# A change to a kernel

A Trainium2 kernel in raw Bass. Each change is traced through the code before it is run; then its result is given, and at the end why.

## The inputs

From the reference program:

~~~python
D_MODEL = 1024
BATCH = 1
SEQ = 512
DEPTH = 2
RG_WIDTH = D_MODEL // 2
RG_BLOCKS = 8
RG_BLOCK = RG_WIDTH // RG_BLOCKS
CONV_WIDTH = 4
RG_C = 8.0
GLA_HEADS = 4
GLA_VDIM = D_MODEL // 2
GLA_KDIM = GLA_VDIM // 2
GLA_HK = GLA_KDIM // GLA_HEADS
GLA_HV = GLA_VDIM // GLA_HEADS
GLA_LOWRANK = 16
GLA_GATE_TAU = 16.0
GLA_CHUNK = 64
EVEN_IN = 2 * RG_WIDTH + 2 * GLA_KDIM + 2 * GLA_VDIM + GLA_LOWRANK
MIX_WIDTH = RG_WIDTH + GLA_VDIM
FOX_HEADS = 16
FOX_HD = D_MODEL // FOX_HEADS
FOX_BLOCK = 128
ODD_IN = 4 * D_MODEL + FOX_HEADS
D_FF = 4 * D_MODEL
N_EVEN = (DEPTH + 1) // 2
N_ODD = DEPTH // 2
ALPHA = (2 * DEPTH) ** 0.25
BETA = (8 * DEPTH) ** -0.25
LN_EPS = 1e-5
RMS_EPS = 1e-6
HEAD_DIM = 64
ATTN_SCALE = HEAD_DIM ** -0.5
ROPE_THETA = 10000.0
Q_BLOCK = 128
NEG_INF = -1e30
NORM_EPS = 1e-6
A_HEADS = D_MODEL // (4 * HEAD_DIM)
A_KV_HEADS = max(1, A_HEADS // 2)
A_WINDOW = 128
B_HEADS = D_MODEL // (4 * HEAD_DIM)
B_KV_HEADS = 1
CMP_STRIDE = 16
SLC_LEN = 64
def setup_inputs(seed=0):
    out = dict(first_inputs(seed))
    for name, value in second_inputs(seed + 1).items():
        if name != "x":
            out[name + "_2"] = value
    return out
def setup_inputs(seed=0):
    import zlib
    import numpy as np
    out = dict(_drawn_inputs(seed))
    spreads = {}
    factors = {'ev_conv_b': 3.51,
     'ev_rg_ba': 54.325,
     'ev_rg_bx': 37.568,
     'ev_gla_w_up': 3.088,
     'ev_gla_b_up': 8.0,
     'ev_gla_norm_g': 6.621,
     'od_b_f': 37.488,
     'od_q_norm_g': 8.0,
     'od_k_norm_g': 8.0,
     'mlp_b1': 3.945,
     'mlp_b2': 2.772,
     'ada_b_2': 3.769,
     'attn_sinks_2': 8.0,
     'cmp_k_w1_2': 4.316,
     'cmp_k_w2_2': 4.387,
     'cmp_pe_k_2': 8.0,
     'cmp_pe_v_2': 8.0,
     'gdn_norm_2': 2.7}
    for name, (base, spread) in spreads.items():
        noise = np.random.default_rng([zlib.crc32(name.encode()), seed]).standard_normal(out[name].shape)
        drawn = base * np.exp(spread * noise) if base else spread * noise
        out[name] = jnp.asarray(drawn.astype(out[name].dtype))
    for name, factor in factors.items():
        out[name] = (out[name] * factor).astype(out[name].dtype)
    return out
~~~

## The kernel

This version passes the check below. Parts that the changes do not touch are left out, as marked.

~~~python
import collections
import numpy as np
import concourse.bass as bass
from concourse import mybir
from concourse.alu_op_type import AluOpType as ALU
P = 128
D = 1024
T = 512
KT = D // P
NTB = T // P
RING = 4
NSPLIT = 3
# ... lines 13 to 28 left out
N_CMP = T // 16 - 1
GH = 4
# ... lines 31 to 35 left out
        self.at, self.n = {}, 0
        for name, width in items:
            self.at[name] = (self.n, width)
            self.n += width
CONST = Columns([("ident", 128), ("ones", 128), ("mean", 128), ("mean4", 128), ("one64", 128), ("mean64", 128), ("tri", 128),
# ... lines 41 to 104 left out
    pk, pn = -k % D, -n % P
# ... lines 106 to 114 left out
        part = w[a:a + per].transpose(1, 0, 2).reshape(P, -1)
# ... lines 116 to 120 left out
        panels = panels_of(np.asarray(w))
        per = len(panels) // len(keys)
        assert per * len(keys) == len(panels), keys
        for n, key in enumerate(keys):
# ... lines 125 to 133 left out
        for half in range(2):
# ... lines 135 to 158 left out
    for half in range(2):
# ... lines 160 to 182 left out
    for key in panel_keys():
# ... lines 184 to 209 left out
def panel_keys():
    def with_ada(panels, a, b):
        out, n = [], len(panels)
        for i, key in enumerate(panels):
# ... lines 214 to 218 left out
        for half in range(2):
# ... lines 220 to 235 left out
    keys = []
    for n in range(4):
        keys += [("ada", 2 * n), ("ada", 2 * n + 8), ("ada", 2 * n + 1), ("ada", 2 * n + 9), ("xr", n)]
    keys += [("q", 0), ("rg",), ("zl",), ("q", 1), ("k", 0), ("k", 1)]
# ... lines 240 to 247 stand in the diff
    return keys
# ... lines 249 to 256 left out
    def step(self, name, by=1):
        sem = self.sem(name)
        self.value[name] += by
        return sem, by
    def mark(self, name, *event, by=1):
        sem = self.sem(name)
        self.value[name] += by
        self.also(name, *event)
        return sem, by
    def also(self, name, *event):
        assert event not in self.made, event
        self.made[event] = (name, self.value[name])
    def last(self, name):
        return self.sem(name), self.value[name]
    def at(self, *event):
        if not self.table:
            return self.sem("unknown"), 1
        name, value = self.table[event]
        return self.sem(name), value
def build(nc, io, table):
    ev = Ledger(nc, table)
    at, mark, step, last = ev.at, ev.mark, ev.step, ev.last
    v, s, g, pe, sp = nc.vector, nc.scalar, nc.gpsimd, nc.tensor, nc.sync
    B = [nc.alloc_psum_tensor(f"bank{k}", [P, 512], F32) for k in range(8)]
    KEYS = panel_keys()
    PANELS = {}
    for n, key in enumerate(KEYS):
# ... lines 284 to 289 left out
    U = sb("work", [P, KT, T])
    UHI = sb_alias("in_high", nc.sbuf_base, [P, KT, T], F32R)
    ULO = sb("in_low", [P, KT, T], F32R)
    U2 = sb_alias("work_2", nc.sbuf_base, [P, KT, T], F32)
    M = sb("mixer_out", [P, KT, T])
    H = sb("hidden", [P, 32, T])
    HSPLIT = sb_alias("hidden_split", nc.sbuf_base, [P, 2, HALF, T], F32R)
    ring = sb("weight_ring", [P, RING, KT * P])
    WHI = sb("weights_high", [P, NSPLIT, KT * P], F32R)
    W2HI = sb_alias("work_3", nc.sbuf_base, [P, NSPLIT, KT * P], F32)
    WLO = sb("weights_low", [P, NSPLIT, KT * P], F32R)
# ... lines 301 to 307 left out
    COL = sb("columns", [P, 256])
# ... lines 309 to 311 left out
    def const(name, rows=P):
        c, w = CONST.at[name]
        return C[0:rows, c:c + w]
# ... lines 315 to 321 left out
    ident, ones = const("ident"), const("ones")
# ... lines 323 to 328 left out
    blk = lambda b: slice(b * P, b * P + P)
    chunk = lambda c: slice(c * 64, c * 64 + 64)
    r4 = lambda ap: ap.rearrange("p (b c) -> p b c", b=NTB)
    over = lambda ap: ap.rearrange("p (a c) -> p a c", a=1).broadcast_to([P, 2 * NTB, 64])
    r8 = lambda ap: ap.rearrange("p (n c) -> p n c", n=2 * NTB)
    half = lambda z: slice(64 * z, 64 * z + 64)
# ... lines 335 to 337 left out
    u_split = lambda k: (UHI[:, k, :], ULO[:, k, :])
# ... lines 339 to 344 left out
    split_turn = {n: i for i, n in enumerate(split_panels)}
    ada_panels = {key[1]: n for n, key in enumerate(KEYS) if key[0] == "ada"}
    hyb_turn = lambda l: split_turn[PANELS[("hyb_out", l, 0)][0]]
    def ahead(key):
        turn = split_turn[PANELS[key][-1]]
        i = turn + NSPLIT - 1
        for l in range(L2):
            if turn < hyb_turn(l):
                i = min(i, hyb_turn(l))
        return split_panels[min(i, len(split_panels) - 1)] + 1
# ... lines 355 to 357 left out
    OG = [Q, Q + 1, K_, K_ + 1]
# ... lines 359 to 368 left out
    NF = H[0:FOX_H, 31, :]
# ... lines 370 to 375 stand in the diff
    tok = wide(AV, 3).rearrange("p (b c) -> p b c", b=NTB)
    av, vsw, sm = (tok[:, :, n * P:n * P + P] for n in range(3))
# ... lines 378 to 383 stand in the diff
    kcmp, vcmp = H[:, CMP, 0:N_CMP], H[0:N_CMP, CMP, 64:128]
# ... lines 385 to 387 left out
    UT, KDEC = 4, 8
    PMB, ATL, XM, XTM, PM, KBG, VBT, EG = range(8)
# ... lines 390 to 394 left out
    gw = lambda e, n: ulo(n) if e == 0 else U[:, n, :]
    ga = lambda h: (B[0], B[6])[h % 2]
    gb_ = lambda h: (B[1], B[7])[h % 2]
# ... lines 398 to 400 left out
    qk = lambda l, h: split_tile(l, 1, h)
    wt = lambda l, h: split_tile(l, 2, h)
    pk = lambda e, n: U2[:, n, 256 * e:256 * e + 256]
    pkb = lambda e, n, z, b: U2[half(z), n, 256 * e + 64 * b:256 * e + 64 * b + 64]
    level_pair = lambda k: M[:, 4 + k % 2, :]
    level_block = lambda e, k, z, b: M[half(z), 4 + k % 2, 256 * e + 64 * b:256 * e + 64 * b + 64]
    out64 = lambda bank, z, b: bank[half(z), 64 * b:64 * b + 64]
    lev = const("levels")
    heads = lambda n: ulo(n).rearrange("p (h e) -> p h e", h=GH)
    state = (heads(4), heads(6))
    v_new = (heads(5), heads(7))
    decay = glast.rearrange("p (h c) -> p h c", h=GH)
    def fox_items():
        items = []
        for hp in range(KT):
# ... lines 416 to 425 left out
        items = []
        add, mul, c0 = const("cmp_add"), const("cmp_mul"), CONST.at["band"][0]
        for hp in range(2):
# ... lines 429 to 438 left out
        for hp in range(2):
# ... lines 440 to 469 left out
    STEPS = {(1 + n // 2, n % 2): what for n, what in enumerate(delta_steps())}
# ... lines 471 to 476 left out
    B_of = lambda key: bank_of[key]
    def rope_raw(key):
        return H[:, BQ + key[2], :] if key[0] == "bq" else TMP[:, 0, 0:T]
    def hidden_ready(event, n, k, a=0):
        return (*event, a + n - 2) if k == 0 else (*event, a + n - 1) if k == n - 1 else None
    def tensor_program():
# ... lines 483 to 486 left out
        def gemm_bank(key):
            turns.append(key)
            bank_of[key] = B[len(turns) % 2]
            if len(turns) > 2:
                pe.wait_ge(*at("evicted", turns[-3]))
            return bank_of[key]
# ... lines 493 to 505 left out
        def gemm(key, x, ktiles=KT, ready=None):
            bank = gemm_bank(key)
            k = 0
            for n in PANELS[key]:
                z = split_turn[n] % NSPLIT
                pe.wait_ge(*at("low", n))
                for j in range(min(KT, ktiles - k)):
                    if ready is not None and ready(k) is not None:
                        pe.wait_ge(*at(*ready(k)))
                    cols = slice(j * P, j * P + P)
                    high, low = x(k)
                    pe.matmul(bank[:, :], WHI[:, z, cols], high, start=(k == 0), stop=False)
                    pe.matmul(bank[:, :], WHI[:, z, cols], low, start=False, stop=False)
                    ins = pe.matmul(bank[:, :], WLO[:, z, cols], high, start=False, stop=(k == ktiles - 1))
# ... lines 520 to 525 stand in the diff
                pe.wait_ge(*at("low", n))
            for k in range(KT + 2):
                between(k)
                for bank, n, j in zip(banks, used, (k, k - 2)):
# ... lines 530 to 533 left out
                    z, cols = split_turn[n] % NSPLIT, slice(j * P, j * P + P)
                    high, low = x(j)
                    pe.matmul(bank[:, :], WHI[:, z, cols], high, start=(j == 0), stop=False)
                    pe.matmul(bank[:, :], WHI[:, z, cols], low, start=False, stop=False)
                    ins = pe.matmul(bank[:, :], WLO[:, z, cols], high, start=False, stop=(j == KT - 1))
# ... lines 539 to 546 stand in the diff
                for j in range(i * per, min(KT, (i + 1) * per)):
                    cols = slice((j - i * per) * width, (j - i * per + 1) * width)
                    for b in range(NTB):
                        out = banks[b][:, 0:width]
                        pe.matmul(out, UHI[:, j, blk(b)], WHI[:, z, cols], start=(j == 0), stop=False)
                        pe.matmul(out, UHI[:, j, blk(b)], WLO[:, z, cols], start=False, stop=False)
                        ins = pe.matmul(out, ULO[:, j, blk(b)], WHI[:, z, cols], start=False, stop=(j == KT - 1))
                ins.then_inc(*mark("panels_used", "used", n))
            ev.also("panels_used", *event)
# ... lines 556 to 597 left out
        def project(key, i, ready, first=0):
# ... lines 599 to 706 left out
        def paired_attention(name, items, probs, turn_banks, slots, begin, fill, out_free):
            n = len(items) // 2
            for d in range(slots):
                if d < n:
                    begin(d)
# ... lines 712 to 730 stand in the diff
                    pair = [(items[i], PT[0:min(P, items[i]["width"]), i % 2, :]) for i in (2 * d - 4, 2 * d - 3)]
# ... lines 732 to 734 left out
                    for c in range(m):
                        for it, turned in pair:
                            ins = pe.matmul(it["out"], it["v"][c], turned[:, blk(c)], start=it["start"] and c == 0,
                                            stop=it["stop"] and c == m - 1, skip_group_check=True)
                    ins.then_inc(*mark("tensor_attention", *name, "product", d - 2))
                for z in range(2):
                    if z:
                        fill(d, 1)
                    if 1 <= d <= n:
                        i = 2 * d - 2 + z
                        w, bank = items[i]["width"], turn_banks[i % len(turn_banks)]
# ... lines 746 to 752 left out
        def fox():
            gemm(("fl",), u_split, ready=lambda k: ("norm_out", "ln", 1, k))
            gemm_tok(("fv", 0), 4, 2, 512, ("fv", 0), B[4:8])
            def norm(hp, z):
                bank = gemm_bank(("fnorm", hp, z))
# ... lines 758 to 780 stand in the diff
                    if d == 0:
# ... lines 782 to 903 left out
        def attention_and_delta(l):
            def begin(d):
                if d == 0:
                    pe.wait_ge(*at("cmp_done", l))
            def fill(d, part):
                if (d, part) in STEPS:
                    delta_step(l, *STEPS[d, part])
                for h in NORM_HEADS.get((d, part), ()):
                    pe.wait_ge(*at("gdn_square", l, 1))
                    ins = pe.matmul(norm_bank(h)[:, :], ones, U[:, 4 + h, :], start=True, stop=True)
                    ins.then_inc(*mark("tensor_gdn", "gdn_norm", l, h))
# ... lines 915 to 918 left out
        def delta_step(l, name, *which):
            if name == "rows":
# ... lines 921 to 927 stand in the diff
                            ins = pe.matmul(out64(gb_(h), z, NTB * n + b), c4(x)[:, b, h:h + 1].broadcast_to([P, 64]),
                                            ident[:, half(z)], start=True, stop=True)
                ins.then_inc(*mark("tensor_gdn", "gdn_rows", l, h))
            elif name == "tok":
# ... lines 932 to 934 left out
# ... lines 935 to 941 stand in the diff
                e = h % 2
                pe.wait_ge(*at("gdn_kbg", l, h))
                pe.wait_ge(*at("gdn_kdec", l, h))
# ... lines 945 to 950 left out
# ... lines 951 to 961 stand in the diff
                hs, k = which
                pe.wait_ge(*at("gdn_mask", l, hs, k))
                for h in hs:
# ... lines 965 to 987 stand in the diff
                    pe.wait_ge(*at("gdn_pc", l, h, 5))
                for turn_ in range(2):
# ... lines 990 to 994 left out
            elif name == "uw":
                hs, turn_ = which
                if turn_ == 0:
                    for h in hs:
                        pe.wait_ge(*at("gdn_xtm_k", l, h, 5))
# ... lines 1000 to 1045 stand in the diff
        gemm_pair([("even_out", 0), ("even_out", 1)], u_split, lambda k: ("even_low", k),
# ... lines 1047 to 1061 left out
    def vector_program():
# ... lines 1063 to 1075 left out
        def prepare(upto):
            nonlocal prepared
            while prepared < upto:
                n = prepared
                prepared += 1
                if KEYS[n][0] == "ada":
                    modulation(n, KEYS[n][1])
                elif n in split_turn:
                    low(n)
# ... lines 1085 to 1186 left out
        def norm_split(event, gain, shift, root, ready=None):
# ... lines 1188 to 1362 left out
        def paired_attention(name, items, probs, turn_banks, slots, bias, fill, end):
            n, sem = len(items) // 2, "vector_attention"
            for d in range(slots):
# ... lines 1366 to 1399 left out
                if 1 <= d <= n:
                    i = 2 * d - 1
                    w, bank = items[i]["width"], turn_banks[i % len(turn_banks)]
                    rows, cols = min(P, w), P * -(-w // P)
# ... lines 1404 to 1407 left out
        def fox():
# ... lines 1409 to 1411 left out
            softplus_neg(sem, H[0:FOX_H, 30, :], z, tmp, "fl")
# ... lines 1413 to 1416 left out
            def normed(hp, z):
                dst = fox_tile(hp, z)
                v.wait_ge(*at("fox_rms", hp, z))
                v.scalar_tensor_tensor(dst, dst, QG if z == 0 else vec1("fox_kg"), H[:, 9, :], ALU.mult,
# ... lines 1421 to 1431 stand in the diff
                v.wait_ge(*at("bias_landed", 2 * hp + e))
                v.tensor_tensor(part, part, const("causal"), ALU.add).then_inc(*step("vector_attention"))
                v.wait_ge(*last("vector_attention"))
# ... lines 1435 to 1444 stand in the diff
            def end(d):
                if d % 4 == 3:
                    hp = d // 4
                    v.wait_ge(*at("fox", "product", d))
# ... lines 1449 to 1510 left out
            softplus_neg(sem, gc, gcol, gl, ("gcol", l))
# ... lines 1512 to 1514 left out
                    *(mark(sem, "gcol", l) if b == NTB - 1 else step(sem)))
# ... lines 1516 to 1564 left out
            def fill(d, part):
                if d == 0:
                    delta_columns(l, part)
                if (d, part) in STEPS:
                    delta_step(l, *STEPS[d, part])
                if (d, part) == (HYB_SLOTS - 2, 0):
                    gated_half(l, 1)
                if d == HYB_SLOTS - 1:
                    for h in (2 * part, 2 * part + 1):
                        v.wait_ge(*at("gdn_rms", l, h))
                        v.tensor_tensor(M[:, 4 + h, :], M[:, 4 + h, :], ulo(4 + h), ALU.mult).then_inc(
                            *mark("vector_gdn", "gdn_mix", l, h))
                    for h in (2 * part, 2 * part + 1):
                        input_low(4 + h, M[:, 4 + h, :], ("hyb_high", l, 4 + h), ("hyb_low", l, 4 + h))
# ... lines 1579 to 1585 left out
        def delta_columns(l, part):
            sem = "vector_gdn"
            if part == 0:
# ... lines 1589 to 1593 left out
                v.scalar_tensor_tensor(crow, lnq, -0.5, gc, ALU.mult, ALU.add).then_inc(*step(sem))
                v.wait_ge(*last(sem))
                v.scalar_tensor_tensor(ngc, lnk, -0.5, gc, ALU.mult, ALU.subtract).then_inc(*step(sem))
                v.wait_ge(*last(sem))
                v.tensor_tensor(gle, gl, ngc, ALU.add).then_inc(*mark(sem, "gdn_exponents", l))
            else:
# ... lines 1600 to 1605 stand in the diff
            def level(hs, k):
# ... lines 1607 to 1613 stand in the diff
            if name == "rows":
# ... lines 1615 to 1623 left out
            elif name == "tok":
                h, = which
                e = h % 2
# ... lines 1627 to 1633 stand in the diff
                v.wait_ge(*at("gdn_kk", l, h))
                v.tensor_tensor(pk(e, ATL), ga(h)[:, 0:256], pk(e, PMB), ALU.mult).then_inc(*step(sem))
                if e == 0:
                    inner(e, h)
                else:
# ... lines 1639 to 1647 stand in the diff
            elif name == "p":
# ... lines 1649 to 1663 left out
            elif name == "last":
                v.wait_ge(*at("gdn_last", l, which[0]))
                for e, h in enumerate(which[0]):
                    v.tensor_tensor(pk(e, XTM), pk(e, XTM), gb_(h)[:, 0:256], ALU.subtract).then_inc(
                        *mark(sem, "gdn_xtm_k", l, h, 5))
            elif name == "uw":
                if which == ((2, 3), 1):
                    v.wait_ge(*at("gdn_w", l, (2, 3)))
# ... lines 1672 to 1681 stand in the diff
                                    ALU.mult).then_inc(*step(sem))
# ... lines 1683 to 1686 left out
            elif name == "kv":
                c, = which
# ... lines 1689 to 1696 stand in the diff
        scales = V1[:, c0:c0 + 96].rearrange("p (s x) -> p s x", x=24)[:, :, 8:24]
        v.tensor_scalar(scales, scales, 1.0, None, ALU.add).then_inc(*step("modulations"))
        scales = V1[:, c0 + 96:c0 + 192].rearrange("p (s x) -> p s x", x=24)[:, :, 8:16]
        v.tensor_scalar(scales, scales, 1.0, None, ALU.add).then_inc(*step("modulations"))
# ... lines 1701 to 1727 left out
    def scalar_program():
# ... lines 1729 to 1735 left out
        def prepare(upto):
            nonlocal prepared
            while prepared < upto:
                n = prepared
                prepared += 1
                if n in split_turn:
                    high(n)
        def evict(key, dst, func=ACT.Copy, view=lambda z: z, **kw):
# ... lines 1744 to 1763 left out
        def inv_sqrt(sem, bank, eps, out, event, scale=1.0, key=None):
# ... lines 1765 to 1926 left out
            def root(h):
                s.wait_ge(*at("gla_norm", h))
                inv_sqrt(sem, B[2 + h], 1e-6, H[:, IT + h, :], ("gla_rms", h), scale=1.0 / P)
# ... lines 1930 to 1967 left out
        def fox():
# ... lines 1969 to 1973 left out
            softplus(sem, z, tmp, "fl")
            evict_blocks(("fv", 0), ("fv", 0, 3), B[4:8], lambda b: H[:, 12 + 2 * b, :], 512, ("fv_out", 0))
            def raw(hp, z):
                key, tile = ("fk" if z else "fq", hp), fox_tile(hp, z)
                evict(key, tile)
                s.wait_ge(*at("evicted", key))
                s.activation(H[:, 8 + 2 * z, :], tile, ACT.Square).then_inc(*mark(sem, "fox_square", hp, z))
            def root(hp, z):
                s.wait_ge(*at("fox_mean", hp, z))
                if z:
                    s.wait_ge(*at("fox_q", hp))
                elif hp:
                    s.wait_ge(*at("fox_k", hp - 1))
                inv_sqrt(sem, B_of(("fnorm", hp, z)), 1e-6, H[:, 9, :], ("fox_rms", hp, z), key=("fnorm", hp, z))
            def gate(hp):
                gt = fox_tile(hp, 2)
                if hp > 1:
                    s.wait_ge(*at("fox_mix", hp - 2))
                evict(("fg", hp), gt, ACT.Exp, scale=-1.0)
                s.wait_ge(*at("evicted", ("fg", hp)))
                s.activation(gt, gt, ACT.Ln, bias=1.0).then_inc(*step(sem))
# ... lines 1995 to 2016 stand in the diff
# ... lines 2017 to 2047 left out
                s.activation(H[64:P, high_, :], M[64:P, src, :], ACT.Copy).then_inc(*mark(sem, "swapped", l, event))
# ... lines 2049 to 2079 left out
            softplus(sem, gcol, gl, ("gcol", l))
# ... lines 2081 to 2152 left out
            def fill(d, part):
                if (d, part) == (0, 0):
                    s.wait_ge(*at("gdn_exponents", l))
                    s.activation(glast, B[7][:, 32:64], ACT.Exp).then_inc(*step("scalar_gdn"))
                    s.activation(brow, COL[:, 64:80], ACT.Exp, scale=0.5).then_inc(*step("scalar_gdn"))
                    s.activation(gle, gle, ACT.Exp).then_inc(*step("scalar_gdn"))
                    s.activation(bege, bege, ACT.Exp).then_inc(*mark("scalar_gdn", "gdn_exp", l))
                if (d, part) in STEPS:
                    delta_step(l, *STEPS[d, part])
                for h in NORM_HEADS.get((d, part), ()):
                    s.wait_ge(*at("gdn_norm", l, h))
                    inv_sqrt("scalar_gdn", norm_bank(h), 1e-6, ulo(4 + h), ("gdn_rms", l, h), scale=1.0 / P)
                for h in {(HYB_SLOTS - 1, 0): (0, 1), (HYB_SLOTS - 1, 1): (2, 3)}.get((d, part), ()):
                    input_high(4 + h, M[:, 4 + h, :], ("gdn_mix", l, h), ("hyb_high", l, 4 + h))
# ... lines 2167 to 2172 left out
        def delta_step(l, name, *which):
            sem = "scalar_gdn"
            if name == "rows":
# ... lines 2176 to 2178 left out
                s.activation(gw(e, EG), ga(h)[:, :], ACT.Exp).then_inc(*mark(sem, "gdn_eg", l, h))
                s.wait_ge(*at("gdn_decay", l, h))
                s.activation(pk(e, PM), pk(e, PM), ACT.Exp).then_inc(*mark(sem, "gdn_pm", l, h))
            elif name == "tok":
# ... lines 2183 to 2194 stand in the diff
                    s.activation(pk(e, XM), ga(h)[:, 0:256], ACT.Copy).then_inc(*mark(sem, "gdn_xm", l, h, 1))
            elif name == "p":
                hs, k = which
                s.wait_ge(*at("gdn_p", l, hs, k))
                for e, h in enumerate(hs):
                    s.activation(pk(e, PM), gb_(h)[:, 0:256], ACT.Copy).then_inc(*mark(sem, "gdn_pc", l, h, k))
            elif name == "uw":
                hs, turn_ = which
                s.wait_ge(*at("gdn_w" if turn_ else "gdn_w_half", l, hs))
                for h in hs:
                    if turn_:
                        s.activation(wt(l, h), gb_(h)[:, :], ACT.Copy).then_inc(*mark(sem, "gdn_uw", l, h))
                    else:
                        s.activation(H[:, UT + h, :], ga(h)[:, :], ACT.Copy).then_inc(*step(sem))
# ... lines 2209 to 2211 left out
                    input_high(c - 1, M[:, c - 1, :], ("hyb_mix", l, c - 1), ("hyb_high", l, c - 1))
# ... lines 2213 to 2220 stand in the diff
                    s.activation(U[:, 4:8, cols], M[:, 4:8, cols], ACT.Square).then_inc(*mark(sem, "gdn_square", l, c // 4))
# ... lines 2222 to 2274 left out
        for n, key in enumerate(KEYS):
# ... lines 2276 to 2324 left out
~~~

## The check

Each version is built for the chip and then run in the instruction-level simulator with its race detector on. The run must end, and the outputs must be finite and agree with the reference within bounds. A version can fail by a data race, a semaphore race, a deadlock, NaN or inf, wrong values, a read of memory that it has not written, or a refusal by the build. The simulator fills memory that was never written with NaN and refuses most reads of bytes that still belong to an earlier tile.

## Change 1, to the kernel above

~~~diff
--- before.py
+++ after.py
@@ -240,8 +240,9 @@
     keys += with_ada([("v", n) for n in range(4)] + [(n, m) for n in ("yr", "gg") for m in range(4)], 16, 24)
     keys += with_ada([("even_out", m) for m in range(KT)], 24, 40)
     keys += with_ada(mlp(0), 40, 96)
-    keys += [("fl",)] + [("fv", 0, n) for n in range(4)] + [("fq", 0)] + [("fv", 1, n) for n in range(4)]
-    keys += [("fk", 0), ("fg", 0)] + [(n, hp) for hp in range(1, KT) for n in ("fq", "fk", "fg")]
+    keys += [("fl",)] + [("fv", 0, n) for n in range(4)] + [("fq", 0), ("fk", 0)] + [("fv", 1, n) for n in range(4)]
+    for hp in range(KT):
+        keys += [("fq", hp + 1), ("fk", hp + 1), ("fg", hp)] if hp < KT - 1 else [("fg", hp)]
     keys += [("fox_out", m) for m in range(KT)]
     keys += with_ada(mlp(1), 96, 160)
     keys += mixer(0) + with_ada(ffn(0), 160, 192) + mixer(1) + ffn(1)
@@ -370,6 +371,7 @@
     QG = COL[:, 80:81]
     fox_tile = lambda hp, z: H[:, 4 * (hp % 2) + z, :]
     fox_bias = lambda hd: H[:, 20 + hd % 4, :]
+    FOX_FILL = ((("fq", 0, 0, 7),), (("fq", 0, 7, 8), ("fk", 0, 0, 4)), (("fk", 0, 4, 8),), (("fg", -1, 0, 8),))
     FOX_PROBS = [PB[:, 0, :], PB[:, 1, :], PB[:, 2, :], H[:, 24, :]]
     AK, KC, VC, KSW, XK = 4, 5, 6, 7, 30
     AQ, BQ, BQR, AV, VSW, SM, CMP, KS2, KW2, AK2 = 16, 18, 20, 22, 23, 24, 25, 26, 27, 28
@@ -378,6 +380,10 @@
     SMC = COL[:, 128:256]
     beta, gcol, gc, gl, bege, gle, lnq, lnk = (SMC[:, z * 16:z * 16 + 16] for z in range(8))
     ngc, brow, crow = gc, gl, lnq
+    beta_s, bege_s, gle_s = gcol, lnk, COL[:, 64:80]
+    scan_kv = lambda h: (B[1], B[0])[h % 2][:, 256 + P * (h // 2):256 + P * (h // 2) + P]
+    scan_o = lambda c, h: B[6 + h % 2][:, P * (c % 2) + 64 * (h // 2):P * (c % 2) + 64 * (h // 2) + 64]
+    of_head = lambda h, ap, swapped: swapped if h % 2 else ap
     c4 = lambda ap: ap.rearrange("p (b h) -> p b h", b=NTB)
     xw = lambda ap: ap.rearrange("p (j n) -> p j n", j=16)
     hid = PT[:, 1, 0:4 * 32].rearrange("p (w m n) -> p w m n", w=2, m=2)
@@ -520,6 +526,22 @@
                     k += 1
                 ins.then_inc(*mark("panels_used", "used", n))
             ev.also("panels_used", "gemm", key)
+        def gemm_some(key, a, b):
+            bank = gemm_bank(key) if a == 0 else B_of(key)
+            n, = PANELS[key]
+            z = split_turn[n] % NSPLIT
+            if a == 0:
+                pe.wait_ge(*at("low", n))
+            for j in range(a, b):
+                cols = slice(j * P, j * P + P)
+                high, low = u_split(j)
+                pe.matmul(bank[:, :], WHI[:, z, cols], high, start=(j == 0), stop=False)
+                pe.matmul(bank[:, :], WHI[:, z, cols], low, start=False, stop=False)
+                ins = pe.matmul(bank[:, :], WLO[:, z, cols], high, start=False, stop=(j == KT - 1))
+            if b == KT:
+                ins.then_inc(*mark("panels_used", "used", n))
+                ev.also("panels_used", "gemm", key)
+            return ins
         def gemm_pair(keys, x, ready, between=lambda k: None):
             banks, used = [gemm_bank(key) for key in keys], [PANELS[key][0] for key in keys]
             for n in used:
@@ -539,8 +561,9 @@
                     if j == KT - 1:
                         ins.then_inc(*mark("panels_used", "used", n))
                         ev.also("panels_used", "gemm", keys[used.index(n)])
-        def gemm_tok(name, panels, per, width, event, banks):
+        def gemm_tok(name, panels, per, width, event, banks, between=lambda i: None):
             for i in range(panels):
+                between(i)
                 n, = PANELS[(*name, i)]
                 z = split_turn[n] % NSPLIT
                 pe.wait_ge(*at("low", n))
@@ -712,19 +735,13 @@
                     for z in range(2):
                         if d:
                             pe.wait_ge(*at(*name, "max", 2 * d - 2 + z))
-                    if items[2 * d]["width"] < 64:
-                        for z in range(2):
-                            it, w = items[2 * d + z], items[2 * d + z]["width"]
-                            pe.matmul(B[2 + z][0:64, 0:w], it["q"][:, 0:64], it["k"], start=True, stop=True)
-                        for z in range(2):
-                            it, w = items[2 * d + z], items[2 * d + z]["width"]
-                            pe.matmul(B[2 + z][64:P, 0:w], it["q"][:, 64:P], it["k"], start=True, stop=True).then_inc(
-                                *mark("tensor_attention", *name, "scores", 2 * d + z))
-                    else:
-                        for z in range(2):
-                            it, w = items[2 * d + z], items[2 * d + z]["width"]
-                            pe.matmul(B[2 + z][:, 0:w], it["q"], it["k"], start=True, stop=True).then_inc(
-                                *mark("tensor_attention", *name, "scores", 2 * d + z))
+                    for z in range(2):
+                        it, w = items[2 * d + z], items[2 * d + z]["width"]
+                        pe.matmul(B[2 + z][0:64, 0:w], it["q"][:, 0:64], it["k"], start=True, stop=True)
+                    for z in range(2):
+                        it, w = items[2 * d + z], items[2 * d + z]["width"]
+                        pe.matmul(B[2 + z][64:P, 0:w], it["q"][:, 64:P], it["k"], start=True, stop=True).then_inc(
+                            *mark("tensor_attention", *name, "scores", 2 * d + z))
                 fill(d, 0)
                 if 2 <= d <= n + 1:
                     out_free(d - 2)
@@ -758,23 +775,27 @@
                 pe.wait_ge(*at("fox_square", hp, z))
                 ins = pe.matmul(bank[:, :], const("mean64"), H[:, 8 + 2 * z, :], start=True, stop=True)
                 ins.then_inc(*mark("tensor_fox", "fox_mean", hp, z))
+            def first_norms(i):
+                if i == 2:
+                    norm(0, 0)
+                    norm(0, 1)
             gemm(("fq", 0), u_split)
+            gemm(("fk", 0), u_split)
             pe.wait_ge(*at("fv_out", 0, NTB - 1))
-            gemm_tok(("fv", 1), 4, 2, 512, ("fv", 1), B[4:8])
-            norm(0, 0)
-            gemm(("fk", 0), u_split)
-            gemm(("fg", 0), u_split)
-            norm(0, 1)
+            gemm_tok(("fv", 1), 4, 2, 512, ("fv", 1), B[4:8], first_norms)
             def begin(d):
                 if d % 4 == 0:
                     pe.wait_ge(*at("fox_k", d // 4))
             def fill(d, part):
                 hp, r = d // 4 + 1, d % 4
-                if hp >= KT:
-                    return
-                if part == 0 and r < 3:
-                    gemm((("fq", "fk", "fg")[r], hp), u_split)
-                if part == 1 and r in (1, 2):
+                if part == 0 and hp < KT:
+                    for name, of, a, b in FOX_FILL[r]:
+                        gemm_some((name, hp + of), a, b)
+                if part == 0 and hp == KT:
+                    ins = gemm_some(("fg", KT - 1), 2 * r, 2 * r + 2)
+                    if r < 3:
+                        ins.then_inc(*mark("tensor_fox", "fox_input_free", r))
+                if part == 1 and r in (1, 2) and hp < KT:
                     norm(hp, r - 1)
             def out_free(d):
                 if d % 4 == 0:
@@ -921,7 +942,9 @@
                 h, = which
                 pe.wait_ge(*(at("gdn_cols", l) if h < 2 else at("gdn_uw", l, h - 2)))
                 for b in range(NTB):
-                    pe.matmul(ga(h)[:, blk(b)], c4(crow)[:, b, h:h + 1].broadcast_to([P, P]), ident, start=True, stop=True)
+                    for y in range(2):
+                        pe.matmul(ga(h)[half(y), blk(b)], c4(crow)[:, b, h:h + 1].broadcast_to([P, 64]), ident,
+                                  start=True, stop=True)
                 for n, x in enumerate((brow, crow)):
                     for b in range(NTB):
                         for z in range(2):
@@ -935,7 +958,12 @@
                 pe.wait_ge(*at("gdn_pmb", l, h))
                 for bank, src in ((ga(h), 4 + h), (gb_(h), 8 + h)):
                     for b in range(NTB):
-                        ins = pe.transpose(bank[:, blk(b)], H[:, src, blk(b)], ident)
+                        if h % 2 == 0:
+                            ins = pe.transpose(bank[:, blk(b)], H[:, src, blk(b)], ident)
+                            continue
+                        for z in range(2):
+                            ins = pe.matmul(bank[half(1 - z), blk(b)], H[:, src, chunk(2 * b + z)], ident,
+                                            start=True, stop=True)
                 ins.then_inc(*mark("tensor_gdn", "gdn_tok", l, h))
             elif name == "kk":
                 h, = which
@@ -951,11 +979,10 @@
             elif name == "xt":
                 for h in which[0]:
                     pe.wait_ge(*at("gdn_xtm", l, h))
-                for turn_ in range(2):
-                    for b in range(NTB):
+                for b in range(NTB):
+                    for z in range(2):
                         for e, h in enumerate(which[0]):
-                            z = turn_ ^ e
-                            ins = pe.matmul(out64(ga(h), z, b), pkb(e, XTM, z, b), const("ident64")[half(z), :],
+                            ins = pe.matmul(out64(ga(h), z, b), pkb(e, XTM, z ^ e, b), const("ident64")[half(z ^ e), :],
                                             start=True, stop=True)
                 ins.then_inc(*mark("tensor_gdn", "gdn_xt", l, which[0]))
             elif name == "p":
@@ -965,23 +992,22 @@
                     pe.wait_ge(*at("gdn_xm", l, h, k))
                     if k > 1:
                         pe.wait_ge(*at("gdn_xtm_k", l, h, k - 1))
-                for turn_ in range(2):
-                    for b in range(NTB):
+                for b in range(NTB):
+                    for z in range(2):
                         for e, h in enumerate(hs):
-                            z = turn_ ^ e
-                            ins = pe.matmul(out64(gb_(h), z, b), level_block(e, k, z, b), pkb(e, XM, z, b),
+                            ins = pe.matmul(out64(gb_(h), z ^ e, b), level_block(e, k, z, b), pkb(e, XM, z, b),
                                             start=True, stop=True)
                 ins.then_inc(*mark("tensor_gdn", "gdn_p", l, hs, k))
             elif name == "q":
                 h, k = which
                 e = h % 2
                 pe.wait_ge(*at("gdn_pc", l, h, k))
-                for turn_ in range(2):
-                    for b in range(NTB):
-                        z = turn_
-                        pe.matmul(out64(ga(h), z, b), pkb(e, XTM, z, b), pkb(e, PM, z, b), start=True, stop=True)
-                        z = 1 - turn_
-                        ins = pe.matmul(out64(gb_(h), z, b), pkb(e, PM, z, b), pkb(e, XTM, z, b), start=True, stop=True)
+                order = [(z, b) for b in range(NTB) for z in range(2)] if e else [(z, b) for z in range(2) for b in range(NTB)]
+                for z, b in order:
+                    w = z ^ e
+                    pe.matmul(out64(ga(h), z, b), pkb(e, XTM, w, b), pkb(e, PM, w, b), start=True, stop=True)
+                    w = 1 - w
+                    ins = pe.matmul(out64(gb_(h), w, b), pkb(e, PM, w, b), pkb(e, XTM, w, b), start=True, stop=True)
                 ins.then_inc(*mark("tensor_gdn", "gdn_q", l, h, k))
             elif name == "last":
                 for h in which[0]:
@@ -1000,46 +1026,46 @@
                     for half_ in range(2):
                         for b in range(NTB):
                             for e, h in enumerate(hs):
-                                z = half_ ^ e
-                                pe.matmul(ga(h)[half(z), blk(b)], pkb(e, XTM, z, b), gw(e, VBT)[half(z), blk(b)],
+                                w = half_ ^ e
+                                pe.matmul(ga(half_)[half(w), blk(b)], pkb(e, XTM, w, b), gw(e, VBT)[half(w), blk(b)],
                                           start=True, stop=True)
                 else:
                     pe.wait_ge(*at("gdn_w_half", l, hs))
                 for b in range(NTB):
                     for y in range(2):
                         for e, h in enumerate(hs):
-                            z = turn_ ^ e
-                            ins = pe.matmul(gb_(h)[half(y), chunk(2 * b + z)], gw(e, KBG)[half(z), chunk(2 * b + y)],
-                                            pkb(e, XTM, z, b), start=True, stop=True)
+                            w = turn_ ^ e
+                            ins = pe.matmul(gb_(h)[half(y), chunk(2 * b + turn_)], gw(e, KBG)[half(w), chunk(2 * b + y)],
+                                            pkb(e, XTM, w, b), start=True, stop=True)
                 ins.then_inc(*mark("tensor_gdn", "gdn_w" if turn_ else "gdn_w_half", l, hs))
             elif name == "scan":
                 c, = which
-                o, ck, ST2, bo = 64 * (c % 2), chunk(c), state[c % 2], B[6 + c % 2]
+                ck, ST2 = chunk(c), state[c % 2]
                 pe.wait_ge(*at("scan_state", l, c))
                 if c == 0:
                     pe.wait_ge(*at("gdn_uw", l, 3))
                 for h in range(GH):
-                    ins = pe.matmul(B[0][o:o + 64, h * P:h * P + P], wt(l, h)[:, ck], ST2[:, h, :], start=True, stop=True)
+                    ins = pe.matmul(B[0][half(c % 2 ^ h % 2), blk(h // 2)], wt(l, h)[:, ck], ST2[:, h, :], start=True, stop=True)
                 ins.then_inc(*mark("tensor_gdn", "scan_w", l, c))
                 if c > 1:
                     pe.wait_ge(*at("scan_out", l, c - 2))
                 for h in range(GH):
                     for z in range(2):
-                        pe.matmul(bo[half(z), h * 64:h * 64 + 64], ST2[:, h, half(z)], H[:, h, ck], start=(h == 0),
+                        pe.matmul(scan_o(c, h)[half(z), :], ST2[:, h, half(z)], H[:, h, ck], start=(h < 2),
                                   stop=False, skip_group_check=True)
             elif name == "kv":
                 c, = which
-                b, o, ck, VN, bo = c // 2, 64 * (c % 2), chunk(c), v_new[c % 2], B[6 + c % 2]
+                b, VN = c // 2, v_new[c % 2]
+                pairs = [(h, c % 2 ^ h % 2, y) for m in range(2) for y in range(2) for h in (2 * m, 2 * m + 1)]
                 pe.wait_ge(*at("scan_vnew", l, c))
                 if c < 7:
-                    for h in range(GH):
-                        ins = pe.matmul(B[1][:, h * P:h * P + P], H[o:o + 64, KDEC + h, blk(b)], VN[o:o + 64, h, :],
+                    for h, w, y in pairs:
+                        ins = pe.matmul(scan_kv(h)[half(y), :], H[half(w), KDEC + h, chunk(2 * b + y)], VN[half(w), h // 2, :],
                                         start=True, stop=True)
                     ins.then_inc(*mark("tensor_gdn", "scan_kv", l, c))
-                for h in range(GH):
-                    for z in range(2):
-                        ins = pe.matmul(bo[half(z), h * 64:h * 64 + 64], VN[o:o + 64, h, half(z)],
-                                        qk(l, h)[o:o + 64, 64 * b:64 * b + 64], start=False, stop=True, skip_group_check=True)
+                for h, w, y in pairs:
+                    ins = pe.matmul(scan_o(c, h)[half(y), :], VN[half(w), h // 2, half(y)],
+                                    qk(l, h)[half(w), 64 * b:64 * b + 64], start=False, stop=True, skip_group_check=True)
                 ins.then_inc(*mark("tensor_gdn", "scan_o", l, c))
         pe.wait_ge(*at("loads"))
         even()
@@ -1421,11 +1447,11 @@
                                        ALU.mult).then_inc(*mark(sem, "fox_q" if z == 0 else "fox_k", hp))
             prepare(ahead(("fv", 0, 3)))
             prepare(ahead(("fq", 0)))
+            prepare(ahead(("fk", 0)))
+            prepare(ahead(("fv", 1, 1)))
+            normed(0, 0)
+            normed(0, 1)
             prepare(ahead(("fv", 1, 3)))
-            normed(0, 0)
-            prepare(ahead(("fk", 0)))
-            prepare(ahead(("fg", 0)))
-            normed(0, 1)
             def bias(i):
                 hp, b, e = i // 8, NTB - 1 - (i % 8) // 2, i % 2
                 part = fox_bias(2 * hp + e)[:, blk(b)]
@@ -1435,10 +1461,12 @@
             def fill(d, part):
                 hp, r = d // 4 + 1, d % 4
                 if hp < KT:
-                    if part == 0 and r < 3:
-                        prepare(ahead((("fq", "fk", "fg")[r], hp)))
+                    if part == 0 and r != 2:
+                        prepare(ahead((("fq", hp), ("fk", hp), None, ("fg", hp - 1))[r]))
                     if part == 1 and r in (1, 2):
                         normed(hp, r - 1)
+                elif part == 0 and r == 0:
+                    prepare(ahead(("fg", KT - 1)))
                 elif hp == KT and part == 1 and r < 3:
                     for k in (2 * r, 2 * r + 1):
                         input_low(k, M[:, k, :], ("fox_high", k), ("fox_low", k))
@@ -1600,6 +1628,11 @@
                 v.wait_ge(*at("gdn_exp", l))
                 v.tensor_tensor(bege, bege, beta, ALU.mult).then_inc(*step(sem))
                 v.tensor_tensor(brow, brow, beta, ALU.mult).then_inc(*mark(sem, "gdn_cols", l))
+                v.wait_ge(*last(sem))
+                for swapped, ap in ((beta_s, beta), (gle_s, gle), (bege_s, bege)):
+                    for z in range(2):
+                        ins = v.tensor_copy(swapped[half(1 - z), :], ap[half(z), :])
+                        ins.then_inc(*(mark(sem, "gdn_swapped", l) if swapped is bege_s and z else step(sem)))
         def delta_step(l, name, *which):
             sem = "vector_gdn"
             col = lambda a, h: c4(a)[:, :, h:h + 1].broadcast_to([P, NTB, P])
@@ -1607,7 +1640,12 @@
                 v.tensor_tensor(r8(level_pair(k)), r8(U2[:, ATL, :]), over(lev[:, k * 64:(k + 1) * 64]), ALU.mult).then_inc(
                     *mark(sem, "gdn_mask", l, hs, k))
             def inner(e, h):
-                v.tensor_tensor(qk(l, h)[:, 0:256], gb_(h)[:, 0:256], pk(e, PM), ALU.mult).then_inc(*step(sem))
+                if e == 0:
+                    v.tensor_tensor(qk(l, h)[:, 0:256], gb_(h)[:, 0:256], pk(e, PM), ALU.mult).then_inc(*step(sem))
+                    return
+                for z in range(2):
+                    v.tensor_tensor(qk(l, h)[half(1 - z), 0:256], gb_(h)[half(z), 0:256], pk(e, PM)[half(z), :],
+                                    ALU.mult).then_inc(*step(sem))
             def with_beta(e, h):
                 v.wait_ge(*at("gdn_pm", l, h))
                 v.tensor_tensor(pk(e, PMB), pk(e, PM), gb_(h)[:, 0:256], ALU.mult).then_inc(*mark(sem, "gdn_pmb", l, h))
@@ -1627,7 +1665,9 @@
                 if e == 0:
                     with_beta(1, h + 1)
                 v.wait_ge(*at("gdn_tok", l, h))
-                v.tensor_tensor(r4(gw(e, KBG)), r4(ga(h)[:, :]), col(bege, h), ALU.mult).then_inc(*mark(sem, "gdn_kbg", l, h))
+                v.wait_ge(*at("gdn_swapped", l))
+                v.tensor_tensor(r4(gw(e, KBG)), r4(ga(h)[:, :]), col(of_head(h, bege, bege_s), h), ALU.mult).then_inc(
+                    *mark(sem, "gdn_kbg", l, h))
             elif name == "kk":
                 h, = which
                 e = h % 2
@@ -1639,9 +1679,13 @@
                     v.wait_ge(*last(sem))
                     v.tensor_tensor(r8(U2[:, XM, :]), r8(U2[:, ATL, :]), over(lev[:, 0:64]), ALU.mult).then_inc(*step(sem))
                     v.wait_ge(*last(sem))
-                    v.tensor_tensor(r8(U2[:, XTM, :]), over(const("ident64")), r8(U2[:, XM, :]), ALU.subtract).then_inc(
-                        *mark(sem, "gdn_xtm", l, h))
-                    ev.also(sem, "gdn_xtm", l, h - 1)
+                    one = const("ident64").rearrange("p (a c) -> p a c", a=1)
+                    v.tensor_tensor(r4(pk(0, XTM)), one.broadcast_to([P, NTB, 64]), r4(pk(0, XM)), ALU.subtract).then_inc(
+                        *mark(sem, "gdn_xtm", l, h - 1))
+                    for z in range(2):
+                        ins = v.tensor_tensor(r4(pk(1, XTM))[half(1 - z), :, :], one[half(z), :, :].broadcast_to([64, NTB, 64]),
+                                              r4(pk(1, XM))[half(z), :, :], ALU.subtract)
+                        ins.then_inc(*(mark(sem, "gdn_xtm", l, h) if z else step(sem)))
                     inner(e, h)
             elif name == "xt":
                 level(which[0], 1)
@@ -1672,10 +1716,10 @@
                     v.memset(state[0], 0.0).then_inc(*mark(sem, "scan_state", l, 0))
             elif name == "scan":
                 c, = which
-                b, o, VN = c // 2, 64 * (c % 2), v_new[c % 2]
+                b, VN = c // 2, v_new[c % 2]
                 v.wait_ge(*at("scan_w", l, c))
-                v.tensor_tensor(VN[o:o + 64, :, :], H[o:o + 64, UT:UT + GH, blk(b)],
-                                B[0][o:o + 64, :].rearrange("p (h e) -> p h e", h=GH), ALU.subtract).then_inc(
+                v.tensor_tensor(VN[:, 0:2, :], H[:, UT + c % 2:UT + GH:2, blk(b)],
+                                B[0][:, 0:256].rearrange("p (m e) -> p m e", m=2), ALU.subtract).then_inc(
                                     *mark(sem, "scan_vnew", l, c))
                 if c < 7:
                     v.tensor_tensor(state[(c + 1) % 2], state[c % 2], decay[:, :, c:c + 1].broadcast_to([P, GH, P]),
@@ -1689,8 +1733,10 @@
                 if c < 7:
                     after_c = state[(c + 1) % 2]
                     v.wait_ge(*at("scan_kv", l, c))
-                    v.tensor_tensor(after_c, after_c, B[1][:, :].rearrange("p (h e) -> p h e", h=GH), ALU.add).then_inc(
-                        *mark(sem, "scan_state", l, c + 1))
+                    for e in range(2):
+                        ins = v.tensor_tensor(after_c[:, e::2, :], after_c[:, e::2, :],
+                                              (B[1], B[0])[e][:, 256:512].rearrange("p (m e) -> p m e", m=2), ALU.add)
+                        ins.then_inc(*(mark(sem, "scan_state", l, c + 1) if e else step(sem)))
                     v.wait_ge(*last(sem))
         v.wait_ge(*at("vec1"))
         c0 = VEC1.at["ada_b"][0]
@@ -1995,22 +2041,30 @@
                 s.wait_ge(*last(sem))
                 s.activation(gt, gt, ACT.Exp, scale=-1.0).then_inc(*mark(sem, "fox_gate", hp))
             raw(0, 0)
+            raw(0, 1)
+            prepare(ahead(("fv", 1, 1)))
+            root(0, 0)
+            root(0, 1)
             evict_blocks(("fv", 1), ("fv", 1, 3), B[4:8], lambda b: H[:, 13 + 2 * b, :], 512, ("fv_out", 1))
-            root(0, 0)
-            raw(0, 1)
-            gate(0)
-            root(0, 1)
             def fill(d, part):
                 hp, r = d // 4 + 1, d % 4
+                if part == 0 and r == 3 and hp <= KT:
+                    gate(hp - 1)
                 if hp < KT:
                     if part == 0:
-                        if r < 2:
-                            raw(hp, r)
+                        if r == 0:
+                            prepare(ahead(("fq", hp)))
+                        elif r == 1:
+                            raw(hp, 0)
+                            prepare(ahead(("fk", hp)))
                         elif r == 2:
-                            gate(hp)
+                            raw(hp, 1)
                     elif r in (1, 2):
                         root(hp, r - 1)
                 elif hp == KT and part == 0 and r < 3:
+                    if r == 0:
+                        prepare(ahead(("fg", KT - 1)))
+                    s.wait_ge(*at("fox_input_free", r))
                     for k in (2 * r, 2 * r + 1):
                         input_high(k, M[:, k, :], ("fox_mix", k), ("fox_high", k))
             paired_attention(("fox",), fox_items(), FOX_PROBS, [B[4], B[5]], FOX_SLOTS, fill, lambda d: None)
@@ -2183,12 +2237,14 @@
                 h, = which
                 e = h % 2
                 s.wait_ge(*at("gdn_tok", l, h))
-                for dst, bank, scale in ((gw(e, VBT), gb_(h), beta), (H[:, KDEC + h, :], ga(h), gle)):
-                    if scale is gle:
+                s.wait_ge(*at("gdn_swapped", l))
+                for n, dst, bank, scale in ((0, gw(e, VBT), gb_(h), of_head(h, beta, beta_s)),
+                                            (1, H[:, KDEC + h, :], ga(h), of_head(h, gle, gle_s))):
+                    if n:
                         s.wait_ge(*at("gdn_kbg", l, h))
                     for b in range(NTB):
                         ins = s.activation(dst[:, blk(b)], bank[:, blk(b)], ACT.Copy, scale=c4(scale)[:, b, h:h + 1])
-                        ins.then_inc(*(mark(sem, "gdn_kdec", l, h) if scale is gle and b == NTB - 1 else step(sem)))
+                        ins.then_inc(*(mark(sem, "gdn_kdec", l, h) if n and b == NTB - 1 else step(sem)))
             elif name == "xt":
                 s.wait_ge(*at("gdn_xt", l, which[0]))
                 for e, h in enumerate(which[0]):
@@ -2213,8 +2269,10 @@
             elif name == "kv":
                 c, = which
                 s.wait_ge(*at("scan_o", l, c))
-                s.activation(M[:, 4:8, chunk(c)], B[6 + c % 2][:, 0:256].rearrange("p (h t) -> p h t", h=GH),
-                             ACT.Copy).then_inc(*mark(sem, "scan_out", l, c))
+                for e in range(2):
+                    ins = s.activation(M[:, 4 + e:8:2, chunk(c)], B[6 + e][:, blk(c % 2)].rearrange("p (m t) -> p m t", m=2),
+                                       ACT.Copy)
+                    ins.then_inc(*(mark(sem, "scan_out", l, c) if e else step(sem)))
                 if c in (3, 7):
                     cols = cols_half(c // 4)
                     s.wait_ge(*last(sem))
~~~

### Trace

1. Hunks in order.
- `panel_keys`: `("fk",0)` moves before the `("fv",1,n)` panels; the loop order becomes fq(hp+1), fk(hp+1), fg(hp).
- `FOX_FILL`: a table of k-ranges per slot r.
- New aliases `beta_s`=gcol, `bege_s`=lnk, `gle_s`=COL[:,64:80]; `scan_kv` (B[1]/B[0], columns 256:512); `scan_o` (B[6]/B[7], columns 0:256).
- `gemm_some`: a partial gemm; `gemm_tok` gains `between`.
- PE `paired_attention`: scores always use two 64-column halves into B[2], B[3].
- PE `fox`: reordered prologue, split fills, new event `fox_input_free` on `tensor_fox`.
- PE rows, tok, xt, p, q, uw, scan, kv: odd heads swap partition halves, and bank assignment changes in uw, scan and kv.
- Vector fox `prepare` order; six swap copies marking `gdn_swapped`; `inner`, tok, XTM, scan, kv reworked.
- Scalar fox order, `gate` at r==3, wait on `fox_input_free`; tok uses swapped scales; kv evicts B[6], B[7].

2. Fox fills. For d=0..3 (hp=1): fq1 k0..6; fq1 k7 and fk1 k0..3; fk1 k4..7; fg0. The `gemm_bank` turns are fq0, fk0, fnorm00, fnorm01, fq1, fk1, fnorm10, fnorm11, fg0, fq2. Banks alternate, and fk1 stays open while fnorm10 uses the other bank. fnorm10 waits evicted fq1 (scalar d=1 part 0); fg0 waits fnorm10 (root, d=1 part 1); fk2 waits fg0 (`gate(0)`, d=3). Each precedes its waiter. For d=28..31, fg7 runs k 0:2 to 6:8, and only r<3 adds `then_inc`, so no instruction carries two.

3. Is UHI overwritten while fg7 reads it? `input_high(k)` for k=2r,2r+1 follows `s.wait_ge(*at("fox_input_free", r))`, and later pieces read only higher k. `input_low` receives `("fox_high", k)`; its body is left out. Closed for UHI.

4. Prologue cycle? At i=2 PE `norm(0,0)` needs `fox_square`, which `raw(0,0)` and `raw(0,1)` give first. Panel fv1,2 needs only `prepare(ahead(("fv",1,1)))`, which covers turn+2, fv1,3, before `root`/`normed`. The scalar `fill` itself has no `prepare` at r==3; `ahead(("fq",hp))` covers fq, fk and fg(hp-1), and `ahead(("fk",hp))` covers fq(hp+1). No panel is missed. The body of `prepare` may repeat in left-out helpers.

5. Gate tile. `gate(hp)` now runs at d=4hp+3 part 0; vector `end(d)` at d%4==3 waits the product of that d, two PE slots later. The wait on `fox_gate` is left out. `fox_mix hp-2` still guards the tile.

6. Swap copies. `gle_s` overwrites COL[:,64:80], read by scalar `activation(brow, COL[:,64:80], Exp)`, which precedes the `gdn_exp` mark that vector waits on. `v.wait_ge(*last(sem))` covers the fresh `bege`. gcol and lnk were last read before `gdn_exponents`, with waits after each printed op. Readers wait `gdn_swapped`. The copies start at partitions 0 and 64 and have one input.

7. Operand partitions. In `inner` and the XTM subtract, the two SBUF inputs both start at `half(z)`; only the output moves. The Trainium skill, VectorE: DVE Perf Modes, has the compiler refuse differing SBUF input starts, which does not arise. In scan the inputs span 128 partitions. Matmul operands share row halves: w with w, z with z. Shapes in kv, into `scan_kv`: lhsT [64,64], rhs [64,128], output [64,128].

8. Layout values. For e=1, xt writes XM in natural halves from swapped XTM; p writes PM at z^1; q reads w=z^e and writes ga at z, gb at w. The uw u-part puts head e, chunk parity `half_`, in `ga(half_)` at half `half_^e`. Scalar copies `ga(h)` to H[UT+h], so UT+2m+parity holds pair m. The scan reads `H[:, UT + c%2 : UT+GH : 2]`, and B[0] `half(c%2 ^ h%2)`, `blk(h//2)` matches. The PE lines of kk and "last" are left out.

9. Row tiles per bank. The Trainium skill, PSUM — Partial Sum Buffer, states that different row tiles may not write one bank at once. In kv, c=0: h=0 uses row tile 0 into B[1] and B[6], h=1 row tile 64 into B[0] and B[7]. Each bank has one row tile. In xt and p, B[0] gets z=0 then z=1, on different output quadrants. In q the two banks alternate w, and each bank's row tile maps to a fixed output half. The uw w-part has one w per bank per turn.

10. Accumulation in `scan_o`. `start=(h < 2)`: h=0 clears B[6], h=1 clears B[7], per half; h=2,3 overwrite disjoint columns; kv adds. Scan c+1 starts again only after kv c in PE order, so cleared bits do no harm. Values hold.

11. Two engines on B[0]. Scan c+1 writes B[0][:,0:256] after `scan_state c+1`, marked on the e=1 add that reads B[0][:,256:512]. kv c writes B[0] after `scan_vnew c`, the read of columns 0:256. The scalar engine does not read B[0] here. Closed.

12. Two engines on B[6] and B[7]. Before the change, chunk c owned `B[6 + c % 2]`, so `scan_out c-2` freed the whole bank. Now every chunk uses both banks, split by columns: c=0 in 0:128, c=1 in 128:256. The scalar engine, after `s.wait_ge(*at("scan_o", l, 0))`, reads `B[6][:, 0:128]` and `B[7][:, 0:128]` on all 128 partitions. PE scan c=1 waits `scan_state 1` (vector) and skips `if c > 1`, then writes B[6][:,128:192] on both halves. Does anything order it against the scalar read? `scan_state 1` follows `scan_kv 0`, which precedes `scan_o 0`, and involves no scalar event. At c=4 the wait is `scan_out 2`, while the scalar read of chunk 3 stays unordered; c=7 against chunk 6 is the same. The same PSUM page says two engines on one bank and quadrant collide even at disjoint columns.

13. Can the surrounding slot order it? Scan and kv steps run from `fill`; the mapping `delta_steps` is left out. The printed PE attention waits between fills are `max` of earlier items and others in left-out lines, so a chain through the scalar queue is not shown. On the printed lines the only guard is `scan_out c-2`, which is one chunk too old for a shared bank.

14. Weighing. Shapes, partitions, values and fox ordering close. The one open fault is the PE write of `scan_o(c+1, h)` against the scalar eviction of chunk c in B[6]/B[7], same bank and quadrants. The bytes are disjoint, so values stay right if the detector tracks bytes only or an attention wait orders the pair indirectly. The forecast is a bank conflict reported as a data race, first at c=1 of the first hybrid layer.

Verdict before the run: it fails with a data race (chance of passing: 45 in 100).

### Result

The version failed with a data race.

~~~text
PsumBankConflict: PSUM bank conflict (core 0): PE WRITE(bank6) and the earlier Activation READ(bank6) both use PSUM bank 6, partitions 0-31, and nothing orders them: the earlier instruction is Activation instruction #1031 and engine PE is only synchronized with Activation instructions through #1030.
Prior Instruction I-23262 : ACT Activation wait:S[tensor_gdn]>=49 out=[dt.float32@mixer_out_set+2048:[[4096, 128], [1024, 2], [1, 64]]] in=[dt.float32@bank6_set:[[512, 128], [1, 128]], 0, 1, 0] func=ActivationFunctionType.Copy  update:S[scalar_gdn]++1
Current Instruction I-8675 :  PE Matmult out=[dt.float32@bank6_set+128:[[512, 64], [1, 64]]] in=[dt.float32@hidden_set+64:[[16384, 128], [1, 64]], dt.float32@work_2_50_set+3072:[[4096, 128], [1, 64]]] start_tensor_calc=True stop_tensor_calc=False tile_size=(128, 64) tile_position=(0, 0) 
~~~

## Trying a fix

Step 12 found it. The PE write at `bank6_set+128` is chunk 1, head 0. Activation #1031 reads columns 0 to 127, chunk 0's eviction; PE is synchronized through #1030. Every chunk from 1 must wait for the preceding `scan_out`; restoring chunk-owned banks would undo the head split.

~~~diff
--- before.py
+++ after.py
@@ -1048,6 +1048,6 @@
                     ins = pe.matmul(B[0][half(c % 2 ^ h % 2), blk(h // 2)], wt(l, h)[:, ck], ST2[:, h, :], start=True, stop=True)
                 ins.then_inc(*mark("tensor_gdn", "scan_w", l, c))
-                if c > 1:
-                    pe.wait_ge(*at("scan_out", l, c - 2))
+                if c > 0:
+                    pe.wait_ge(*at("scan_out", l, c - 1))
                 for h in range(GH):
                     for z in range(2):
~~~

`scan_out` of chunk c-1 is marked on the second eviction, so both reads of B[6] and B[7] are covered before any write of chunk c. The new risk is a cycle, but that eviction waits only for `scan_o` of chunk c-1, which PE issued earlier, and likely sits in the preceding fill. The scan matmuls into B[0] stay ahead of the wait. A later fault that this one hid is the larger doubt. Chance of passing: 85 in 100.

The patched version passed the check.

The run confirms that waiting for `scan_out` of chunk c-1 removes the conflict, and the check found no cycle and no second fault behind it; the patched version was not run on a chip. It cures the fault. It gives up the overlap of a chunk's output matmuls with the preceding eviction, and PE work queued behind waits too. That the eviction sits in the preceding fill was a guess at the left-out `delta_steps`.

## Why change 1 failed

The rule comes from the Trainium skill, PSUM — Partial Sum Buffer: two engines may not use one bank and quadrant at once, even at disjoint columns. In the original kernel chunk c owned `B[6 + c % 2]`, so the wait for `scan_out` of chunk c-2 named the bank's previous reader.

On a chip an overlap would raise `PSUM_COLLISION` (status 1004) and could corrupt the evicted values (not run).

The trace in hindsight. Step 12 decided it, naming the reported pair.

False: step 7, "In `inner` ... the two SBUF inputs"; `inner` has one SBUF input, since `gb_(h)` is PSUM. False: step 9, "In xt and p, B[0]"; p writes `gb_(h)`, B[1] and B[7]. False for `rows`: step 1, "odd heads swap partition halves, and bank assignment changes"; that hunk splits the `ga(h)` output into two 64-partition halves for every head, with no swap and the same bank.

Settled: the doubt of steps 13 and 14; no chain orders the pair, and for two engines in PSUM the check works by bank and quadrant, not bytes.

Steps 3, 4, 5, 6 (last read of gcol), 8 and 13 rested partly on left-out lines. Step 9 accepted two row tiles in one bank on different quadrants; the patched version keeps that, unsettled for the chip.

To carry over. When a change re-maps double-buffered PSUM outputs from one bank per turn to column ranges of shared banks, recount the write-after-read wait: directly or through other waits, it must cover the last reader of the bank and quadrant, not only of the columns.
